# A change to a kernel

A Trainium2 kernel in Tile. Each change is traced through the code before it is run; then its result is given, and at the end why.

## The inputs

From the reference program:

~~~python
D_MODEL = 1024
BATCH = 1
SEQ = 256
DEPTH = 1
N_HEADS = 8
HEAD_DIM = 64
ATTN_WIDTH = N_HEADS * HEAD_DIM
KV_RANK = 128
IDX_HEADS = 8
IDX_DIM = 64
TOPK_MAX = 256
Q_BLOCK = 128
CHUNK = 128
GMLP_GROUPS = 4
GMLP_GROUP_DIM = 128
GMLP_WIDTH = GMLP_GROUPS * GMLP_GROUP_DIM
NUM_BUCKETS = 32
MAX_DISTANCE = 128
N_GROUPS = 4
EXPERTS_PER_GROUP = 8
N_EXPERTS = N_GROUPS * EXPERTS_PER_GROUP
TOP_K_INNER = 2
D_FF_EXPERT = 256
EPS = 1e-6
IN_SIZES = (ATTN_WIDTH, KV_RANK, IDX_HEADS * IDX_DIM, IDX_DIM, IDX_HEADS, GMLP_WIDTH, GMLP_WIDTH, D_MODEL, D_MODEL)
IN_COLS = ATTN_WIDTH + KV_RANK + IDX_HEADS * IDX_DIM + IDX_DIM + IDX_HEADS + 2 * GMLP_WIDTH + 2 * D_MODEL
DEPTH_2 = 2
D_RG = D_MODEL
RG_HEADS = 8
RG_HEAD_DIM = D_RG // RG_HEADS
D_ML = D_MODEL
ML_HEADS = 4
ML_HEAD_DIM = D_ML // ML_HEADS
D_MIX = D_RG + D_ML
D_IN = 2 * D_RG + 3 * D_ML
CONV_WIDTH = 4
RG_C = 8.0
ML_CHUNK = 128
_drawn_inputs = setup_inputs
def setup_inputs(seed=0):
    out = dict(first_inputs(seed))
    for name, value in second_inputs(seed + 1).items():
        if name != "x":
            out[name + "_2"] = value
    return out
def setup_inputs(seed=0):
    import zlib
    import numpy as np
    out = dict(_drawn_inputs(seed))
    spreads = {}
    factors = {'kv_norm_g': 4.859,
     'ln_v_g': 8.0,
     'ln_v_b': 8.0,
     'b_spatial': 8.0,
     'norm2_g': 3.461,
     'router_group_b': 3.947,
     'router_expert_b': 3.647,
     'final_norm_g': 5.505,
     'norm_g_2': 8.0,
     'rg_conv_b_2': 6.334,
     'rg_w_a_2': 3.06,
     'rg_b_a_2': 8.0,
     'rg_b_x_2': 8.0,
     'ml_conv_b_2': 8.0,
     'ml_w_if_2': 8.0,
     'ml_norm_g_2': 8.0,
     'final_g_2': 2.854}
    for name, (base, spread) in spreads.items():
        noise = np.random.default_rng([zlib.crc32(name.encode()), seed]).standard_normal(out[name].shape)
        drawn = base * np.exp(spread * noise) if base else spread * noise
        out[name] = __import__('jax').numpy.asarray(drawn.astype(out[name].dtype))
    for name, factor in factors.items():
        out[name] = (out[name] * factor).astype(out[name].dtype)
    return out
~~~

## The kernel

This version passes the check below. Parts that the changes do not touch are left out, as marked.

~~~python
from contextlib import ExitStack
import numpy as np
import concourse.bass as bass
import concourse.tile as tile
from concourse import mybir
from concourse._compat import with_exitstack
F32 = mybir.dt.float32
F32R = mybir.dt.float32r
I32 = mybir.dt.int32
AF = mybir.ActivationFunctionType
OP = mybir.AluOpType
AX = mybir.AxisListType
P = 128
T = 256
D = 1024
KT = 8
NEXP = 32
CAP = 64
# ... lines 19 to 141 left out
def model(ctx, tc, A, out, dbg=None):
    nc = tc.nc
    V, S, G, TE, SY = nc.vector, nc.scalar, nc.gpsimd, nc.tensor, nc.sync
    cp = ctx.enter_context(tc.tile_pool(name="cp", bufs=1))
    wp = ctx.enter_context(tc.tile_pool(name="wp", bufs=8))
    pp = ctx.enter_context(tc.tile_pool(name="pp", bufs=1, space=bass.MemoryType.PSUM))
    dr = ctx.enter_context(tc.tile_pool(name="dr", bufs=1, space=bass.MemoryType.DRAM))
    uid = [0]
    def nm(s):
        uid[0] += 1
        return f"{s}_{uid[0]}"
    def psum(tag="mm", bufs=4):
        return pp.tile([P, 512], F32, tag=tag, name=nm(tag), bufs=bufs)
    def psum_a():
        return psum("at", 2)
    def psum_t():
        return psum("tp", 2)
    def f32(ap):
        return ap.bitcast(F32)
    def dump(name, ap):
        if dbg is not None and name in dbg:
# ... lines 163 to 167 left out
    SY.dma_start(out=x1[:, 0, :], in_=xr[:, 0, :])
    S.dma_start(out=cst[:, 0:NCFIRST], in_=A["cst"][:, 0:NCFIRST])
    SY.dma_start(out=x1[:, 1, :], in_=xr[:, 1, :])
    S.dma_start(out=vec[:, 0:NFIRST], in_=A["vecs"][:, 0:NFIRST])
# ... lines 172 to 174 left out
    def cc(name):
        o, n = _CST[name]
        return cst[:, o:o + n]
    ident, eps, one, mhalf = cc("ident"), cc("eps"), cc("one"), cc("mhalf")
# ... lines 179 to 181 left out
        SY.dma_start(out=t, in_=A["rows"][0:1, o:o + n].to_broadcast([P, n]))
# ... lines 183 to 185 left out
    V.tensor_scalar(out=onesr, in0=ident, scalar1=0.0, scalar2=1.0, op0=OP.mult, op1=OP.add)
    ones = f32(onesr[:])
    V.tensor_copy(idr, ident[0:4, 0:4])
    def spread(pool, tag, cols, o):
        n = cols.shape[1]
        parts = [pool.tile([P, 4], F32R, tag=f"sp{j}", name=nm("sp"), bufs=2) for j in range(2)]
        V.tensor_copy(parts[0][:, 0:n], cols)
        V.tensor_tensor(out=parts[1][:, 0:n], in0=cols, in1=f32(parts[0][:, 0:n]), op=OP.subtract)
        for j, x in enumerate(parts):
            dg = pool.tile([P, 4, P], F32R, tag=tag, name=nm("dg"), bufs=2)
            G.tensor_tensor(out=dg[:, 0:n], in0=ident.rearrange("p (o t) -> p o t", o=1).to_broadcast([P, n, P]),
                            in1=f32(x[:, 0:n]).rearrange("p (v o) -> p v o", o=1).to_broadcast([P, n, P]), op=OP.mult)
            TE.matmul(o, lhsT=onesr, rhs=dg[:, 0:n].rearrange("p v t -> p (v t)"), start=j == 0, stop=j == 1)
    def wload(src, n, rows=P):
# ... lines 200 to 204 left out
        SY.dma_start(out=v, in_=src)
        return t
    def mm3(o, nk, term, start=True, stop=True, keep=False):
        for k in range(nk):
            lh, ll, rh, rl = term(k)
            pin = tc.keep_in_program_order if keep else lambda r: None
            pin(TE.matmul(o, lhsT=lh, rhs=rh, start=start and k == 0, stop=False))
            pin(TE.matmul(o, lhsT=lh, rhs=rl, start=False, stop=False))
            pin(TE.matmul(o, lhsT=ll, rhs=rh, start=False, stop=stop and k == nk - 1))
    def col_chunk(w, c0, n, kt=KT):
        return wload(w[:, c0:c0 + n].rearrange("(k p) c -> p k c", p=P), kt * n)
    splits = {}
    def split(h, l, src):
        splits[S] = S.activation(out=h, in_=src, func=AF.Copy)
        splits[V] = V.tensor_tensor(out=l, in0=src, in1=f32(h), op=OP.subtract)
    UNIT = 1024
    sp = None
    def split_cols(t, n, w, kt=KT, into=None):
# ... lines 223 to 228 left out
        for k0, c0 in order:
            m = min(w, n - c0)
            h, l = into.pop(0) if into else (sp.tile([P, UNIT], F32R, tag=tag, name=nm(tag)) for tag in ("wh", "wl"))
            hv, lv = (x[:, 0:per * m].rearrange("p (k c) -> p k c", k=per) for x in (h, l))
            src = tv[:, k0:k0 + per, c0:c0 + m]
            split(hv, lv, src)
# ... lines 235 to 246 left out
    def head_scale(i, junk, g2):
        ss, u = sums[:, i], scales[0][:, i, :]
        for n in range(2):
            j = junk[:, 512 * n:512 * n + 512]
            meansq(half(x1, i, n), ss[:, 0, n:n + 1], j, S)
            V.scalar_tensor_tensor(out=j, in0=j, scalar=1.0, in1=g2[n], op0=OP.mult, op1=OP.mult, accum_out=ss[:, 1, n:n + 1])
        V.scalar_tensor_tensor(out=u[:, 0:1], in0=ss[:, 0, 0:1], scalar=EPS, in1=ss[:, 0, 1:2], op0=OP.add, op1=OP.add)
        V.scalar_tensor_tensor(out=u[:, 1:2], in0=u[:, 0:1], scalar=EPS, in1=ss[:, 1, 0:1], op0=OP.mult, op1=OP.add)
        V.tensor_tensor(out=u[:, 1:2], in0=u[:, 1:2], in1=ss[:, 1, 1:2], op=OP.add)
        return rsqrt(u, 0)
    def token_scale(o, acc, j, src, junk, last):
        meansq(src, acc[:, j:j + 1], junk[:, 0:src.shape[1]], S)
        if j == 1:
            r = V.scalar_tensor_tensor(out=o, in0=acc[:, 0:1], scalar=EPS, in1=acc[:, 1:2], op0=OP.add, op1=OP.add)
        elif j:
            r = V.tensor_tensor(out=o, in0=o, in1=acc[:, j:j + 1], op=OP.add)
        if last:
# ... lines 264 to 274 stand in the diff
    def meansq(src, o, junk, eng):
        if eng is S:
            return S.activation(out=junk, in_=src, func=AF.Square, scale=D ** -0.5, accum_out=o)
        else:
            return V.scalar_tensor_tensor(out=junk, in0=src, scalar=1.0 / D, in1=src, op0=OP.mult, op1=OP.mult, accum_out=o)
    def rsqrt(o, e=EPS):
        if e:
            G.tensor_scalar(out=o, in0=o, scalar1=e, scalar2=None, op0=OP.add)
        return G.tensor_tensor(out=o, in0=o, in1=mhalf.to_broadcast(list(o.shape)), op=OP.pow)
    def transpose_to(xn, emit):
        for k2 in range(4):
            pt = psum_a() if k2 % 2 else psum_t()
            for a in range(2):
                k = 2 * k2 + a
                for i in range(2):
                    TE.transpose(pt[:, a * T + i * P:a * T + (i + 1) * P], xn[:, i, k * P:(k + 1) * P], ident)
            for a in range(2):
                emit(2 * k2 + a, pt[:, a * T:(a + 1) * T])
    cact = cp.tile([P, KT], F32, name="cact")
    mods = [cp.tile([P, 16], F32, name=f"mods{l}") for l in range(2)]
# ... lines 295 to 316 stand in the diff
        l, c, a = folds.pop()
        pt = psum_t()
        for j in range(4):
            TE.matmul(pt[:, j:j + 1], lhsT=a[:, j * P:(j + 1) * P], rhs=cc("r32"), start=True, stop=True)
        m = mods[l][:, 4 * c:4 * c + 4]
        V.tensor_tensor(out=m, in0=pt[:, 0:4], in1=vc(f"bad{l}", 4 * c, 4), op=OP.add)
        if c in (2, 3):
            V.scalar_tensor_tensor(out=m, in0=m, scalar=1.0, in1=vc(f"ng{l}", 4 * (c - 2), 4), op0=OP.add, op1=OP.mult)
    lams = [cp.tile([P, 2, 8], F32, name=f"lams{l}") for l in range(2)]
    def lam_consts():
        V.tensor_tensor(out=vc("ng0", 0, 8), in0=vc("ng0", 0, 8), in1=vc("fng", 0, 8), op=OP.mult)
        for l in range(2):
            c8, c9 = lams[l][:, 0], lams[l][:, 1]
            lam = vc(f"lam{l}", 0, 8)
            G.tensor_scalar(out=c8, in0=lam, scalar1=-1.0, scalar2=None, op0=OP.mult)
# ... lines 332 to 344 left out
    for p in range(NP + 1):
        if p < NP:
            gu = [[w[0, 2 * p + q].rearrange("(p k) c -> p k c", k=KT) for w in (A["w_gate"], A["w_up"])] for q in range(2)]
            if p:
                chunks += [(("g", p), [w[:, 4 * hf:4 * hf + 4, :] for w in gu[q]]) for hf in range(2) for q in range(2)]
            else:
                chunks += [(("g", p), [w[:, 2 * j:2 * j + 2, :] for q in range(2) for w in gu[q]]) for j in range(4)]
        if p:
            chunks += [(("d", p - 1), [A["w_down"][0, 2 * (p - 1) + q].rearrange("(f p) c -> p f c", p=P)[:, :, 512 * n:512 * n + 512] for q in range(2)])
# ... lines 354 to 356 left out
    def eload():
# ... lines 358 to 360 left out
        at = nslot[0] % 17
# ... lines 362 to 368 left out
        loaded.setdefault(key, []).append(t)
        o = 0
        for src in parts:
            n = src.shape[1] * src.shape[2]
            tc.keep_in_program_order(SY.dma_start(out=t[:, o:o + n].rearrange("p (a b) -> p a b", a=src.shape[1]), in_=src))
# ... lines 374 to 378 left out
    be = side.enter_context(tc.tile_pool(name="b1e", bufs=1, side="right"))
    with tc.tile_pool(name="b1", bufs=1) as bp, tc.tile_pool(name="sp1", bufs=3) as sp:
# ... lines 381 to 403 left out
        SY.dma_start(out=rb, in_=A["rel_bias"])
        SY.dma_start(out=cs2, in_=A["cst2"])
        SY.dma_start(out=wuk, in_=A["w_uk"][0].rearrange("r h d -> r (h d)"))
        SY.dma_start(out=wuv, in_=A["w_uv"][0].rearrange("r h d -> r (h d)"))
        SY.dma_start(out=cst[:, NCFIRST:], in_=A["cst"][:, NCFIRST:])
        SY.dma_start(out=vec[:, NFIRST:], in_=A["vecs"][:, NFIRST:])
# ... lines 410 to 412 left out
        pt = psum()
# ... lines 414 to 416 left out
        jk = bp.tile([P, 2, D], F32, tag="hl", name="jk")
# ... lines 418 to 429 left out
        hl = bp.tile([P, KT, T], F32R, tag="hl", name="hl")
# ... lines 431 to 437 left out
        pb = psum_t()
        TE.matmul(pb[0:8, 0:256], lhsT=rb, rhs=cs2[:32, 384:640], start=True, stop=True)
        S.activation(out=brow[:, 0:256], in_=pb[0:8, 0:256], func=AF.Copy)
        bd = dr.tile([P, 8, 384], F32, name="bd")
        SY.dma_start(out=bd.rearrange("p h j -> h p j"), in_=brow.rearrange("h (o j) -> h o j", o=1).to_broadcast([8, P, 384]))
# ... lines 443 to 449 left out
        S.activation(out=qiT[:, 0:256], in_=pck[:, 256:512], func=AF.Copy)
        csq = be.tile([P, T], F32, tag="rel", name="csq", bufs=3)
        S.activation(out=csq, in_=pck[:, 0:256], func=AF.Square)
# ... lines 453 to 455 left out
        last = S.activation(out=csd, in_=pms[:, 0:256], func=AF.Sqrt, scale=1.0 / 128, bias=eps)
        with tc.issue_after(last.ins):
            S.activation(out=cact, in_=vc("c", 0, 8), func=AF.Silu)
        V.reciprocal(out=csd, in_=csd)
        ckT = be.tile([P, T], F32, name="ckT")
        V.scalar_tensor_tensor(out=ckT, in0=pck[:, 0:256], scalar=vc("kvg"), in1=csd, op0=OP.mult, op1=OP.mult)
        ps = psum()
        proj(first[1], two(ps))
        S.activation(out=qiT[:, 256:768], in_=ps, func=AF.Copy)
        ps = psum()
        proj(first[2], [(0, 128, ps[:, 0:256]), (128, 72, ps[:72, 256:512])])
        S.activation(out=qiT[:, 768:1024], in_=ps[:, 0:256], func=AF.Copy)
# ... lines 468 to 471 left out
        V.tensor_scalar(out=wiT[64:72, :], in0=ps[64:72, 256:512], scalar1=float(np.float32((8 ** -0.5) * (64 ** -0.5))), scalar2=None, op0=OP.mult)
        wi = be.tile([P, 2, 8], F32, name="wi")
        pt = psum_t()
# ... lines 475 to 478 left out
        for i in range(2):
            n = 128 * (i + 1)
            acc = be.tile([P, n], F32, name=f"acc{i}")
            for j2 in range(2):
                pr = [psum_a(), psum_a()]
# ... lines 484 to 507 left out
        SY.dma_start(out=wsp, in_=A["w_spatial"][0].rearrange("g i j -> i g j"))
# ... lines 509 to 520 left out
        for i in range(2):
            n = 128 * (i + 1)
            s = sc[i]
            for j2 in range(2):
                pr = [psum_a(), psum_a()]
# ... lines 526 to 538 left out
            for h in range(8):
                last = S.activation(out=s[:, h, :], in_=s[:, h, :], func=AF.Exp, bias=mx[:, h:h + 1], accum_out=sm[:, h:h + 1])
# ... lines 541 to 562 left out
        with tc.issue_after(last.ins):
            last = lam_consts()
        side.close()
        we = moe.enter_context(tc.tile_pool(name="we", bufs=5, side="right", reuse_waits="tile"))
        units = [(0, c) for c in range(4)]
# ... lines 568 to 574 left out
        for c in range(2):
            t = col_chunk(w_in, 1736 + 256 * c, 256)
            f = split_cols(t, 256, 256)
            pb = [psum(), psum()]
# ... lines 579 to 602 left out
        G.affine_select(out=wsp, in_=wsp, pattern=[[0, 4], [-1, P]], compare_op=OP.is_ge, fill=0.0, base=0, channel_multiplier=1)
        wsT = ba.tile([P, 512], F32, name="wsT")
        pt = psum_t()
        for g in range(4):
            TE.transpose(pt[:, g * P:(g + 1) * P], wsp[:, g, :], ident)
        S.activation(out=wsT, in_=pt, func=AF.Copy)
# ... lines 609 to 626 left out
        G.tensor_tensor(out=rwv, in0=rwv, in1=vc("n2g", 0, 8).rearrange("p (k o) -> p k o", o=1).to_broadcast([P, KT, 36]), op=OP.mult)
# ... lines 628 to 644 left out
        for q, (w, xh, xl) in enumerate(((A["w_proj_b"][0], gmh, gml), (A["w_proj_a"][0], oh_, ol_))):
            for c in range(2):
                t = wload(w[:, 512 * c:512 * c + 512].rearrange("(k p) c -> p k c", p=P), 2048)
                f = split_cols(t, 512, 256, 4)
                for a2 in range(2):
                    ps = psum()
# ... lines 651 to 657 left out
        mh = bp.tile([P, KT, T], F32R, tag="hh", name="mh")
        ml = bp.tile([P, KT, T], F32R, tag="hl", name="ml")
        for a in range(4):
            s_ = slice(2 * a, 2 * a + 2)
            V.tensor_tensor(out=sg[0][:, s_, :], in0=sg[0][:, s_, :], in1=sg[1][:, s_, :], op=OP.add)
            S.activation(out=mh[:, s_, :], in_=sg[0][:, s_, :], func=AF.Copy)
            V.tensor_tensor(out=ml[:, s_, :], in0=sg[0][:, s_, :], in1=f32(mh[:, s_, :]), op=OP.subtract)
        dump("mergedT", sg[0])
        def out_proj(w, nk, xh, xl, finish, into, between=None, ahead=None, late={}, pieces=1):
            acc = {}
            for i in range(2):
                for n in range(2):
                    m = 512 // (pieces if i and n else 1)
                    for c in range(0, 512, m):
                        acc[i, n, c] = (psum_a() if c else psum())[:, 0:m]
            fs = []
            for k2 in range(nk // 2):
                t = wload(w[k2 * 256:(k2 + 1) * 256, :].rearrange("(k p) c -> p k c", p=P), 2048)
                fs.append(split_cols(t, 1024, 512, 2, into=into() if k2 == nk // 2 - 1 else None))
                if between:
                    between()
                if k2 < nk // 2 - 2:
                    steps = [(2 * k2 + kk, *x) for kk in range(2) for x in acc]
                elif k2 == nk // 2 - 2:
                    before = list(splits.values())
                    continue
                else:
                    steps = [(k, *x) for x in acc for k in range(nk - 4, nk)]
                for k, i, n, c in steps:
                    if ahead and (k, i, n) == (nk - 4, 0, 1):
                        with ExitStack() as st:
                            for x in before:
                                st.enter_context(tc.issue_after(x.ins))
                            ahead()
                    if (k, n, i) in late and not c:
                        late[k, n, i]()
                    ps = acc[i, n, c]
                    mm3(ps, 1, lambda _: (xh(k, i), xl(k, i)) + fs[k // 2](k % 2, 512 * n + c, 512 * n + c + ps.shape[1]),
                        start=k == 0, stop=k == nk - 1, keep=k2 == nk // 2 - 1)
                    if k == nk - 1:
                        finish(i, n, c, ps)
        top.close()
        ro = moe.enter_context(tc.tile_pool(name="ro", bufs=1, side="right", reuse_waits="tile"))
        rbr = row(ro, "rb")
        iota = ro.tile([P, 256], F32, name="iota")
        SY.dma_start(out=iota, in_=A["cst3"])
        r2 = ro.tile([P, 2, 4], F32, name="r2")
        lg = ro.tile([P, 2, 36], F32, name="lg")
        def small(n, name):
            return ro.tile([P, 2, n], F32, name=nm(name))
        prio = cc("prio")
        gmx, gat, gq, pen = small(1, "gmx"), small(4, "gat"), small(1, "gq"), small(4, "pen")
        m8, k8 = small(8, "m8"), small(8, "k8")
        le, tk, key, M, oh1, oh2, ovm = (small(32, x) for x in ("le", "tk", "key", "M", "oh1", "oh2", "ovm"))
        pm, tmp = le, tk
# ... lines 713 to 728 stand in the diff
                r = TE.transpose(pt[:, k * P:(k + 1) * P], x1[:, i, (4 * n + k) * P:(4 * n + k + 1) * P], ident)
                if keep:
                    tc.keep_in_program_order(r)
            V.tensor_copy(h2T[:, i, 4 * n:4 * n + 4, :].rearrange("p k t -> p (k t)"), pt)
        def r_logits(i, n, keep=False):
            if n == 0:
                rlg[i] = psum_a()
            for k in range(4 * n, 4 * n + 4):
                r = TE.matmul(rlg[i][:, 0:36], lhsT=h2T[:, i, k, :], rhs=rwv[:, k, :], start=k == 0, stop=k == KT - 1)
                if keep:
                    tc.keep_in_program_order(r)
            return r
        def r_choice(i):
            V.scalar_tensor_tensor(out=lg[:, i, :], in0=rlg[i][:, 0:36], scalar=r2[:, i, 3:4], in1=rbr, op0=OP.mult, op1=OP.add)
            V.tensor_reduce(out=gmx[:, i, :], in_=lg[:, i, 0:4], axis=AX.X, op=OP.max)
            V.scalar_tensor_tensor(out=gat[:, i, :], in0=lg[:, i, 0:4], scalar=gmx[:, i, :], in1=prio[:, 0:4], op0=OP.is_equal, op1=OP.mult)
            V.tensor_reduce(out=gq[:, i, :], in_=gat[:, i, :], axis=AX.X, op=OP.max)
            V.tensor_scalar(out=pen[:, i, :], in0=gat[:, i, :], scalar1=gq[:, i, :], scalar2=NEG, op0=OP.not_equal, op1=OP.mult)
            V.tensor_tensor(out=le[:, i, :].rearrange("p (g e) -> p g e", g=4), in0=lg[:, i, 4:36].rearrange("p (g e) -> p g e", g=4),
                            in1=pen[:, i, :].rearrange("p (g o) -> p g o", o=1).to_broadcast([P, 4, 8]), op=OP.add)
            V.max(out=m8[:, i, :], in_=le[:, i, :])
            V.scalar_tensor_tensor(out=tk[:, i, :], in0=le[:, i, :], scalar=m8[:, i, 1:2], in1=prio, op0=OP.is_ge, op1=OP.mult)
            V.scalar_tensor_tensor(out=key[:, i, :], in0=le[:, i, :], scalar=m8[:, i, 0:1], in1=tk[:, i, :], op0=OP.is_equal, op1=OP.add)
            V.max(out=k8[:, i, :], in_=key[:, i, :])
# ... lines 753 to 763 stand in the diff
                V.scalar_tensor_tensor(out=tmp[:, i, :], in0=pm[:, i, :], scalar=1.0, in1=oh[:, i, :], op0=OP.mult, op1=OP.mult, accum_out=s4[:, i, j:j + 1])
            return last
        def fin1(i, n, c, ps):
            nonlocal rlast
            w = ps.shape[1]
            xs = half(x1, i, n)[:, c:c + w]
            V.tensor_tensor(out=xs, in0=xs, in1=ps, op=OP.add)
            jk = bp.tile([P, KT, T], F32, tag="sg0", name=nm("jk")).rearrange("p k t -> p (k t)")
# ... lines 772 to 793 stand in the diff
                self.pg = s4
                if g:
                    self.pg = bp.tile([P, 2, 2], F32, tag="pg", name=nm("pg"), bufs=2)
                    with tc.issue_after(last.ins):
                        V.tensor_scalar(out=self.pg, in0=s4[:, :, 0:2], scalar1=-float(256 * g), scalar2=None, op0=OP.add)
                self.oht = bp.tile([P, 2, 256], F32R, tag="sOH", name=nm("oht"), bufs=2)
# ... lines 800 to 803 left out
        def onehot(g):
            s = Slots(g)
            for i in range(2):
                s.half(i)
# ... lines 808 to 816 stand in the diff
        V.tensor_scalar(out=ngm, in0=gmx, scalar1=-1.0, scalar2=None, op0=OP.mult)
        gex, gsum = small(4, "gex"), small(1, "gsum")
        for i in range(2):
            S.activation(out=gex[:, i, :], in_=lg[:, i, 0:4], func=AF.Exp, bias=ngm[:, i, :], accum_out=gsum[:, i, :])
        with tc.issue_after(last.ins):
            for i in range(2):
                V.scalar_tensor_tensor(out=ovm[:, i, :], in0=rank[i][:, 0:32], scalar=float(CAP), in1=M[:, i, :], op0=OP.is_ge, op1=OP.mult)
            gw = small(1, "gw")
            V.reciprocal(out=gw, in_=gsum)
            ee = small(1, "ee")
            V.tensor_tensor(out=ee, in0=m8[:, :, 1:2], in1=m8[:, :, 0:1], op=OP.subtract)
            S.activation(out=ee, in_=ee, func=AF.Exp)
# ... lines 829 to 834 stand in the diff
            xg = [bp.tile([P, KT, P], F32, tag="xg", name=nm("xg"), bufs=3) for _ in range(2)]
            for k2 in range(KT // 2):
                ps = psum()
                for a in range(2):
                    k = 2 * k2 + a
                    n = 0
                    for i in range(2):
                        for part in (h2h, h2l):
                            TE.matmul(ps[:, 256 * a:256 * a + 256], lhsT=part[i][:, k, :], rhs=oht[:, i, :], start=n == 0, stop=n == 3)
                            n += 1
                for q in range(2):
                    for a in range(2):
# ... lines 847 to 850 left out
                        else:
                            S.activation(out=xg[q][:, k, :], in_=o, func=AF.Copy, scale=vc("n2gp", k))
            return xg
        with tc.issue_after(placed.ins):
            xgs = dict(enumerate(gather(oht0)))
        pr = psum_t()
        for i in range(2):
            TE.matmul(pr[:, 0:32], lhsT=ones, rhs=M[:, i, :], start=i == 0, stop=i == 1)
        ovi = bp.tile([1, 1], I32, name="ovi")
        with tc.issue_after(last.ins):
            V.tensor_reduce(out=ovi, in_=pr[0:1, 0:32], axis=AX.X, op=OP.max)
        while folds:
            ada_fold()
        over = nc.values_load(ovi[0:1, 0:1], min_val=0, max_val=2 * T)
        with tc.If(over > CAP):
# ... lines 866 to 868 left out
                V.scalar_tensor_tensor(out=cw[:, i, :], in0=oh2[:, i, :], scalar=s4[:, i, 3:4], in1=tmp[:, i, :], op0=OP.mult, op1=OP.add)
            V.tensor_tensor(out=cw, in0=cw, in1=ovm, op=OP.mult)
            hfT = [bp.tile([P, KT, P], F32, name=nm("hfT"), **at) for at in (dict(tag="xg", bufs=3), dict(tag="bc"))]
            for i in range(2):
# ... lines 873 to 879 stand in the diff
                gus = [psum(), psum()]
# ... lines 881 to 894 stand in the diff
                        TE.transpose(pt[:, f * P:(f + 1) * P], sil[:, f * P:(f + 1) * P], ident)
                    heT = bp.tile([P, T], F32, tag="heT", name=nm("heT"), bufs=2)
                    V.tensor_copy(heT, pt[:, 0:256])
# ... lines 898 to 915 stand in the diff
            wd = loaded["d", pair]
            sil, ohs = hidden.pop(pair)
            pt = psum_t()
            for f in range(2):
                TE.transpose(pt[:, f * P:(f + 1) * P], sil[:, f * P:(f + 1) * P], ident)
            heT = bp.tile([P, T], F32, tag="heT", name=nm("heT"), bufs=2)
            S.activation(out=heT, in_=pt[:, 0:256], func=AF.Copy)
            ys = [(bp if n else ro).tile([P, 2, 512], F32R, tag=f"y{n}", name=nm("ys")) for n in range(2)]
            for n, y in enumerate(ys):
                po = psum()
# ... lines 926 to 929 left out
                S.activation(out=y[:, 0, :], in_=po, func=AF.Copy)
                V.tensor_tensor(out=y[:, 1, :], in0=po, in1=f32(y[:, 0, :]), op=OP.subtract)
            ready.append((ys, ohs))
        def back(then=None):
            ys, ohs = ready.pop()
            for i in range(2):
                for n, y in enumerate(ys):
                    ps = psum()
                    for part in range(2):
                        r = TE.matmul(ps, lhsT=ohs[:, i * P:(i + 1) * P], rhs=y[:, part, :], start=part == 0, stop=part == 1)
# ... lines 940 to 944 left out
        for pair in range(NP):
            eloads(6 * pair + 23)
            ws = loaded["g", pair]
            xg = xgs[pair]
# ... lines 949 to 960 stand in the diff
                    o = q * CAP
                    if pair:
                        w = ws[2 * (k // 4) + q][:].rearrange("p (g k c) -> p g k c", g=2, k=4)[:, :, k % 4, :]
                    else:
                        w = ws[k // 2][:].rearrange("p (q g k c) -> p q g k c", q=2, g=2, k=2)[:, q, :, k % 2, :]
                    r = TE.matmul(gu[64 * q:64 * q + 64, :], lhsT=xg[:, k, o:o + CAP], rhs=w, start=k == 0, stop=k == KT - 1)
# ... lines 967 to 973 stand in the diff
                with tc.issue_after(r.ins) if pair + 1 < NP else ExitStack():
                    back()
            if pair % 2 and pair + 1 < NP:
                xgs[pair + 1], xgs[pair + 2] = gather(onehot((pair + 1) // 2))
# ... lines 978 to 980 left out
        G.tensor_tensor(out=g, in0=g, in1=g, op=OP.mult)
        g2 = [psum_a(), psum_a()]
        for k in range(8):
            TE.matmul(g2[k // 4][:, (k % 4) * P:(k % 4 + 1) * P], lhsT=ident[0:8, k:k + 1].to_broadcast([8, P]), rhs=g, start=True, stop=True)
# ... lines 985 to 988 left out
        last = back(lambda i: i or head_scale(0, jk, g2))
        last = warm(16, last, h2h[0][:, 0:4, :])
        dump("x1m", x1)
    with tc.tile_pool(name="b2", bufs=1, reuse_waits="tile") as bp, tc.tile_pool(name="sp2", bufs=3, reuse_waits="tile") as sp:
# ... lines 993 to 997 left out
        SY.dma_start(out=wif, in_=A["gates"])
        units = []
        def unit():
            if units:
                ada_unit(bp, *units.pop(0))
            else:
                ada_fold()
        class Head:
            def __init__(self, l):
                self.l = l
                self.xn = a8("xn")[:, 0:2 * D].rearrange("p (i d) -> p i d", i=2)
                self.hh, self.hl = fmv(a8("hh", F32R)), fmv(a8("hl", F32R))
                self.pins = [None] * 4
                self.junk = a8("junk")
            def norm(self, *parts):
                r = {}
                for i, n, on in parts or [(i, n, V if n else S) for i in range(2) for n in range(2)]:
                    o, x, u = half(self.xn, i, n), half(x1, i, n), scales[self.l][:, i, 1:2]
                    if on is S:
                        r[0] = S.activation(out=o, in_=x, func=AF.Copy, scale=u)
# ... lines 1018 to 1020 left out
            def transpose(self, i, keep=False):
                self.pt = [psum_t(), psum_a()]
                for k in range(8):
                    r = TE.transpose(self.pt[k // 4][:, k % 4 * P:(k % 4 + 1) * P], self.xn[:, i, k * P:(k + 1) * P], ident)
                    if keep:
                        tc.keep_in_program_order(r)
                self.turned = r
            def evac(self, i):
                m = mods[self.l]
                for k4, pt in enumerate(self.pt):
                    t = self.junk[:, 1024 * i + 512 * k4:1024 * i + 512 * k4 + 512]
                    for k in range(4):
                        kk = 4 * k4 + k
                        o, x = (y[:, k * P:(k + 1) * P] for y in (t, pt))
                        sc, b = m[:, 8 + kk:9 + kk], m[:, kk:kk + 1]
                        if k4:
                            self.pins[0] = S.activation(out=o, in_=x, func=AF.Identity, scale=sc, bias=b)
# ... lines 1038 to 1040 left out
                    h, lo = (x[:, 4 * k4:4 * k4 + 4, i * P:(i + 1) * P] for x in (self.hh, self.hl))
                    if k4:
                        self.pins[0] = S.activation(out=h, in_=t, func=AF.Copy)
                    else:
                        self.pins[1] = V.tensor_copy(h, t)
                    if k4 and self.l and not i:
                        return lambda: V.tensor_tensor(out=lo, in0=t, in1=f32(h), op=OP.subtract)
                    self.pins[2 + k4] = V.tensor_tensor(out=lo, in0=t, in1=f32(h), op=OP.subtract)
# ... lines 1049 to 1052 left out
        head.transpose(0)
        head_scale(1, jk[:, 1024:2048], g2)
        head.evac(0)
        head.norm((1, 0, V), (1, 1, S))
# ... lines 1057 to 1063 stand in the diff
            w_in2 = A["w_in_2"][l]
            dump(f"hT{l}", f32(hhv))
            def tm_product(i, f, after=None):
                o = psum()[:, 0:256]
                for k in range(KT):
                    with tc.issue_after(after.ins) if after and k > 3 else ExitStack():
                        mm3(o, 1, lambda _: (hhv[:, k, i * P:(i + 1) * P], hlv[:, k, i * P:(i + 1) * P]) + f(k, 0, 256),
                            start=k == 0, stop=k == KT - 1)
                return o
            gz0 = bp.tile([P, 2, 256], F32, tag="gz0", name=nm("gz0"))
            for i in range(2):
                S.activation(out=gz0[:, i, :], in_=tm_product(i, heads[l], None if i else head.turned), func=AF.Silu)
            def fm_chunk(c0, evac):
                f = split_cols(col_chunk(w_in2, c0, 256), 256, P)
                ps = psum()
                for a in range(2):
                    mm3(ps[:, 256 * a:256 * a + 256], KT, lambda k: f(k, 128 * a, 128 * a + 128) + (hhv[:, k, :], hlv[:, k, :]))
# ... lines 1081 to 1083 left out
            def padded_chunks(c0, name, wname, bname, out, after=None):
                xv = fmv(a8(name), 259)
                G.memset(xv[:, :, 0:3], 0.0)
                for c in range(4):
                    def ev(ps, c=c):
                        S.activation(out=xv[:, 2 * c:2 * c + 2, 3:259], in_=ps[:].rearrange("p (a t) -> p a t", a=2), func=AF.Copy)
                    if after is None or c > 1:
                        fm_chunk(c0 + 256 * c, ev)
                    else:
                        with ExitStack() as st:
                            for x in after:
# ... lines 1095 to 1097 left out
                    for a in range(2):
                        k = 2 * c + a
                        S.activation(out=o[:, a, :], in_=xv[:, k, 3:259], func=AF.Identity, scale=vc(wname, 24 + k), bias=vc(bname, k))
# ... lines 1101 to 1106 left out
            def xg_out(c):
                ks = slice(2 * c, 2 * c + 2)
                return xg_[:, ks], lambda: split(xgh[:, ks], xgl[:, ks], xg_[:, ks])
            padded_chunks(0, "xr", f"rcw{l}", f"rcb{l}", xg_out, head.pins)
            xch, xcl = fmv(a8("xch", F32R)), fmv(a8("xcl", F32R))
            def xc_out(c):
                t = bp.tile([P, 2, T], F32, tag="wt", name=nm("xc"), bufs=2)
                ks = slice(2 * c, 2 * c + 2)
                def then():
                    og_last[0] = S.activation(out=t, in_=t, func=AF.Silu)
                    split(xch[:, ks], xcl[:, ks], t)
                return t, then
            xm = padded_chunks(2048, "xm", f"mcw{l}", f"mcb{l}", xc_out)
            if l == 0:
                g = wload(A["rows"][0:1, _ROW["fng"][0]:_ROW["fng"][0] + D].to_broadcast([P, D]), D)
                for i in range(2):
                    V.tensor_tensor(out=x1[:, i, :], in0=x1[:, i, :], in1=g[:, 0:D], op=OP.mult)
            c8, c9 = lams[l][:, 0], lams[l][:, 1]
            vv = a8("v")[:, 0:2056].rearrange("p (i h e) -> p i h e", i=2, h=4)
            G.memset(vv[:, :, :, 256:257], 1.0)
            rt, it = fmv(a8("rt")), fmv(a8("it"))
            wr = wp.tile([P, 2048], F32, tag="w", name=nm("w"))
            for q, nmw in enumerate(("rg_w_a_2", "rg_w_x_2")):
# ... lines 1130 to 1239 left out
            def weights():
# ... lines 1241 to 1244 left out
                for h in range(4):
                    pm = psum_t()
                    for j in range(2):
                        TE.matmul(pm[:, 0:256], lhsT=idr[:, h:h + 1].to_broadcast([4, P]), rhs=nMs[j], start=j == 0, stop=j == 1)
                    wt = bp.tile([P, 512], F32, tag="wt", name=nm("wt"), bufs=2)
                    md = bp.tile([P, T], F32, tag="ht", name=nm("md"), bufs=2)
                    V.tensor_tensor(out=md.rearrange("p (i t) -> p i t", i=2), in0=pm[:, 0:256].rearrange("p (i t) -> p i t", i=2),
                                    in1=cc("mdiag").rearrange("p (o t) -> p o t", o=1).to_broadcast([P, 2, P]), op=OP.add)
# ... lines 1253 to 1256 left out
            def outputs():
                for h in range(4):
                    ps = [psum_a(), psum_t()]
# ... lines 1260 to 1268 left out
                    for i in range(2):
# ... lines 1270 to 1272 left out
                        S.activation(out=jt, in_=hv, func=AF.Square, scale=1.0 / 16, accum_out=sq8[:, 2 * h + i:2 * h + i + 1])
# ... lines 1274 to 1278 left out
            mh_, ml_ = a8("mh", F32R), a8("ml", F32R)
            mhv, mlv = fmv(mh_), fmv(ml_)
            def emit_m(k, pt):
                S.activation(out=mhv[:, k, :], in_=pt, func=AF.Copy, scale=vc(f"mlg{l}", k))
                V.scalar_tensor_tensor(out=mlv[:, k, :], in0=pt, scalar=vc(f"mlg{l}", k), in1=f32(mhv[:, k, :]), op0=OP.mult, op1=OP.subtract)
# ... lines 1284 to 1286 left out
            for c, then in enumerate((weights, outputs, lambda: transpose_to(hs, emit_m), lambda: None)):
                def ev(ps, c=c):
                    hs_ = slice(2 * c, 2 * c + 2)
                    t = bp.tile([P, 2, T], F32, tag="wt", name=nm("rz"), bufs=2)
                    S.activation(out=t, in_=ps[:].rearrange("p (a t) -> p a t", a=2), func=AF.Silu)
                    V.tensor_tensor(out=t, in0=t, in1=th[:, hs_], op=OP.mult)
                    S.activation(out=rhv[:, hs_], in_=t, func=AF.Copy)
                    V.tensor_tensor(out=rlv[:, hs_], in0=t, in1=f32(rhv[:, hs_]), op=OP.subtract)
# ... lines 1295 to 1300 left out
                else:
                    first = []
                    fm_chunk(1024, first.append)
# ... lines 1304 to 1307 left out
            o = _ROW[f"bga{l}"][0]
            SY.dma_start(out=gb[:, 0:D], in_=A["rows"][0:1, o:o + D].to_broadcast([P, D]))
            for n in range(2):
                pb = psum_t()
# ... lines 1312 to 1318 stand in the diff
                SY.dma_start(out=gr[:, 0:D], in_=A["rows"][0:1, _ROW["fg"][0]:_ROW["fg"][0] + D].to_broadcast([P, D]))
                fss = bp.tile([P, 2, 4], F32, tag="fss", name=nm("fss"))
            def final(i):
                u = fss[:, i, 3:4]
                for n in range(2):
# ... lines 1324 to 1326 left out
                    else:
                        S.activation(out=xs, in_=xs, func=AF.Copy, scale=u)
                    (S, SY)[n].dma_start(out=orr[:, i, 512 * n:512 * n + 512], in_=xs)
            def fin2(i, n, c, ps):
                w = ps.shape[1]
                cs = slice(512 * n + c, 512 * n + c + w)
                last = n and c + w == 512
# ... lines 1334 to 1340 left out
                if l:
                    token_scale(fss[:, i, 3:4], fss[:, i], n + c // 256, xs, fj, last)
                    V.tensor_tensor(out=xf[:, i, cs], in0=xs, in1=gr[:, cs], op=OP.mult)
                    if last:
                        final(i)
                else:
                    if i and n and not c:
                        head.rest = head.evac(0)
                    r = token_scale(scales[1][:, i, 1:2], sums[:, i].rearrange("p a n -> p (a n)"), n + c // 256, xs, head.junk[:, 1024 * i:], last)
                    if i and last:
                        with tc.issue_after(r.ins):
                            head.rest()
                    if last:
                        head.norm((i, 0, V), (i, 1, S))
            out_proj(A["w_out_2"][l], 16,
# ... lines 1356 to 1362 left out
_RAW = ["x", "w_in", "w_uk", "w_uv", "rel_bias", "w_spatial", "w_proj_a", "w_proj_b", "w_out", "w_gate", "w_up", "w_down",
# ... lines 1364 to 1368 left out
    a["rows"] = pack_rows(i)
    a["gates"] = pack_gates(i)
    a["cst"], a["cst2"], a["cst3"] = constants()
    return a
# ... lines 1373 to 1379 stand in the diff
    with tile.TileContext(nc, schedule_with_timeline_sim=True) as tc:
        model(tc, aps, out)
    r = run_bass_kernel_spmd(nc, [{f"in_{k}": v for k, v in arrays.items()}], core_ids=[0])
    return r.results[0]["out_0"]
~~~

## The check

Each version is built for the chip and then run in the instruction-level simulator with its race detector on. The run must end, and the outputs must be finite and agree with the reference within bounds. A version can fail by a data race, a semaphore race, a deadlock, NaN or inf, wrong values, a read of memory that it has not written, or a refusal by the build. The simulator fills memory that was never written with NaN and refuses most reads of bytes that still belong to an earlier tile. Tile gives a tile its slot at its first write; tiles of one tag take their slots in the order in which the code first writes them, while other ready work may be reordered; a deadlock over slots is found when the kernel is built.

## Change 1, to the kernel above

~~~diff
--- before.py
+++ after.py
@@ -264,11 +264,13 @@
             rsqrt(o, 0)
             return r
     heads = {}
-    def warm(n, after, x):
+    def warm(n, after, x, keep=False):
         pt = psum_t()
         with tc.issue_after(after.ins):
             for _ in range(n):
                 r = TE.matmul(pt, lhsT=onesr, rhs=x, start=True, stop=True)
+                if keep:
+                    tc.keep_in_program_order(r)
         return r
     def head_load(l):
         heads[l] = split_cols(col_chunk(A["w_in_2"][l], 4096, 256), 256, 256, into=wtiles())
@@ -295,22 +297,28 @@
     def ada_load(l, c):
         return [wload(A["w_ada_2"][l][hf * 512:(hf + 1) * 512, c * 512:(c + 1) * 512].rearrange("(k p) c -> p k c", p=P), 2048) for hf in range(2)]
     def ada_unit(pool, l, c, ws=None, a=None):
+        acc = psum()
+        for hf, w in enumerate(ws or ada_load(l, c)):
+            r = ada_mm(acc, w, hf)
+        if ws is None:
+            ada_fold()
+        ada_end(pool, l, c, acc, a)
+        return r
+    def ada_mm(acc, w, hf, pin=lambda r: r):
+        for k in range(4):
+            r = pin(TE.matmul(acc[32 * k:32 * k + 32, :], lhsT=cact[:, hf * 4 + k:hf * 4 + k + 1].to_broadcast([P, 32]), rhs=w[:, k * 512:(k + 1) * 512],
+                              start=hf == 0, stop=hf == 1))
+        return r
+    def ada_end(pool, l, c, acc, a=None):
         if a is None:
             a = pool.tile([P, 512], F32, tag="ada", name=nm("ada"), bufs=2)
-        acc = psum()
-        for hf, w in enumerate(ws or ada_load(l, c)):
-            for k in range(4):
-                r = TE.matmul(acc[32 * k:32 * k + 32, :], lhsT=cact[:, hf * 4 + k:hf * 4 + k + 1].to_broadcast([P, 32]), rhs=w[:, k * 512:(k + 1) * 512],
-                              start=hf == 0, stop=hf == 1)
         S.activation(out=a, in_=acc, func=AF.Copy)
-        if ws is None:
-            ada_fold()
         if c < 4:
             folds.append((l, c, a))
         else:
             gates.append(a)
-        return r
     folds, gates = [], []
+    nexts = [(1, c) for c in range(4)]
     def ada_fold():
         if not folds:
             return
@@ -713,16 +721,12 @@
         s4 = ro.tile([P, 2, 4], F32, name="s4")
         h2T = bp.tile([P, 2, KT, P], F32, tag="sg1", name="h2T")
         rlg, rank, rlast = {}, {}, None
-        h2h, h2l, h2 = {}, {}, {}
+        h2h, h2l = ([ro.tile([P, KT, P], F32R, name=f"h2{x}{i}") for i in range(2)] for x in "hl")
         def x1k(i):
             return x1[:, i, :].rearrange("t (p k) -> t k p", k=KT)
-        def r_tokens(i, pool):
-            h2[i] = pool.tile([P, D], F32, tag=f"y{i}", name=nm("h2"))
-            h2h[i], h2l[i] = (pool.tile([P, KT, P], F32R, name=f"h2{x}{i}") for x in "hl")
-            h2k = h2[i].rearrange("t (k p) -> t k p", k=KT)
-            S.activation(out=h2h[i], in_=x1k(i), func=AF.Copy, scale=r2[:, i, 3:4])
-            S.activation(out=h2k, in_=x1k(i), func=AF.Copy, scale=r2[:, i, 3:4])
-            V.tensor_tensor(out=h2l[i], in0=h2k, in1=f32(h2h[i][:]), op=OP.subtract)
+        def r_tokens(i, n):
+            c = slice(64 * n, 64 * n + 64)
+            split(h2h[i][:, :, c], h2l[i][:, :, c], x1k(i)[:, :, c])
         def r_transpose(i, n, keep=False):
             pt = psum_t()
             for k in range(4):
@@ -753,11 +757,12 @@
             V.tensor_scalar(out=M[:, i, :], in0=key[:, i, :], scalar1=k8[:, i, 1:2], scalar2=None, op0=OP.is_ge)
             for j, oh in enumerate((oh1, oh2)):
                 V.tensor_scalar(out=oh[:, i, :], in0=key[:, i, :], scalar1=k8[:, i, j:j + 1], scalar2=None, op0=OP.is_equal)
-        def r_place(i):
+        def r_place(i, keep=False):
             pr = rank[i] = psum_a()
+            pin = tc.keep_in_program_order if keep else lambda r: r
             if i:
-                TE.matmul(pr[:, 0:32], lhsT=ones, rhs=M[:, 0, :], start=True, stop=False)
-            last = TE.matmul(pr[:, 0:32], lhsT=cc("upper"), rhs=M[:, i, :], start=not i, stop=True)
+                pin(TE.matmul(pr[:, 0:32], lhsT=ones, rhs=M[:, 0, :], start=True, stop=False))
+            last = pin(TE.matmul(pr[:, 0:32], lhsT=cc("upper"), rhs=M[:, i, :], start=not i, stop=True))
             V.tensor_tensor(out=pm[:, i, :], in0=pr[:, 0:32], in1=cc("base"), op=OP.add)
             V.scalar_tensor_tensor(out=pm[:, i, :], in0=pr[:, 0:32], scalar=float(CAP), in1=pm[:, i, :], op0=OP.is_lt, op1=OP.mult)
             for j, oh in enumerate((oh1, oh2)):
@@ -772,22 +777,40 @@
             token_scale(r2[:, i, 3:4], r2[:, i], n + c // 256, xs, jk, n and c + w == 512)
             if (i, n) == (1, 0):
                 r_choice(0)
-                r_tokens(0, ro)
+            if not i:
+                r_tokens(0, n)
+            if i and n and c == 0:
+                r_tokens(1, 0)
             if i and n and c + w == 512:
-                r_transpose(1, 1)
-                rlast = r_logits(1, 1)
-                r_place(0)
+                pin = tc.keep_in_program_order
+                a = [psum(), psum()]
+                ada_mm(a[0], aws[0][0], 0, pin)
+                r_transpose(1, 1, True)
+                ada_mm(a[0], aws[0][1], 1, pin)
+                rlast = r_logits(1, 1, True)
+                for hf in range(2):
+                    ada_mm(a[1], aws[1][hf], hf, pin)
+                r_choice(1)
+                r_tokens(1, 1)
+                for j in range(2):
+                    ada_end(ro, *nexts.pop(0), a[j])
         late = {(6, 0, 1): lambda: [r_transpose(0, n, True) for n in range(2)],
                 (7, 0, 1): lambda: [r_logits(0, n, True) for n in range(2)],
+                (4, 1, 1): lambda: r_place(0, True),
                 (6, 1, 1): lambda: r_transpose(1, 0, True),
                 (7, 1, 1): lambda: r_logits(1, 0, True)}
+        aws = []
+        def between():
+            if len(splits_done) == 3:
+                aws.extend(ada_load(*u) for u in nexts[:2])
+            splits_done.append(0)
+        splits_done = []
         def into1():
             return [tuple(t4(tag, nm("wo"), F32R) for tag in tags) for tags in (("qT", "qiT"), ("KT", "Vt"))]
-        out_proj(A["w_out"][0], 8, lambda k, i: mh[:, k, i * P:(i + 1) * P], lambda k, i: ml[:, k, i * P:(i + 1) * P], fin1, into1, late=late, pieces=2)
+        out_proj(A["w_out"][0], 8, lambda k, i: mh[:, k, i * P:(i + 1) * P], lambda k, i: ml[:, k, i * P:(i + 1) * P], fin1, into1, between, late=late, pieces=2)
         dump("x1", x1)
     with moe, tc.tile_pool(name="mo", bufs=1, reuse_waits="tile") as bp:
         mo = bp
-        r_tokens(1, bp)
         eloads(17)
         class Slots:
             def __init__(self, g):
@@ -808,9 +831,9 @@
             return s.oht
         slots = Slots(0)
         slots.half(0)
-        warm(6, rlast, h2h[0][:, 0:4, :])
-        r_choice(1)
-        last = r_place(1)
+        warm(4, rlast, h2h[0][:, 0:4, :], True)
+        last = r_place(1, True)
+        warm(6, rlast, h2h[0][:, 0:4, :], True)
         oht0 = slots.oht
         placed, last = last, slots.half(1)
         ngm = small(1, "ngm")
@@ -829,6 +852,7 @@
             den = small(1, "den")
             V.tensor_scalar(out=den, in0=ee, scalar1=1.0, scalar2=None, op0=OP.add)
             V.reciprocal(out=den, in_=den)
+            V.tensor_tensor(out=gw, in0=gw, in1=r2[:, :, 3:4], op=OP.mult)
             V.tensor_tensor(out=s4[:, :, 2:3], in0=gw, in1=den, op=OP.mult)
             V.tensor_tensor(out=s4[:, :, 3:4], in0=s4[:, :, 2:3], in1=ee, op=OP.mult)
         def gather(oht):
@@ -873,7 +897,7 @@
                 for k4 in range(2):
                     pt = psum_t()
                     for k in range(4):
-                        TE.transpose(pt[:, k * P:(k + 1) * P], h2[i][:, (4 * k4 + k) * P:(4 * k4 + k + 1) * P], ident)
+                        TE.transpose(pt[:, k * P:(k + 1) * P], x1k(i)[:, 4 * k4 + k, :], ident)
                     for k in range(4):
                         V.tensor_scalar(out=hfT[i][:, 4 * k4 + k, :], in0=pt[:, k * P:(k + 1) * P], scalar1=vc("n2gp", 4 * k4 + k), scalar2=None, op0=OP.mult)
             for e in range(NEXP):
@@ -881,14 +905,14 @@
                 for g, w in enumerate((A["w_gate"], A["w_up"])):
                     for kq in range(4):
                         wf = bp.tile([P, 2, FF], F32, tag="sOH", name=nm("wf"), bufs=2)
-                        G.dma_start(out=wf, in_=w[0, e].rearrange("(p k) c -> p k c", k=KT)[:, 2 * kq:2 * kq + 2, :])
+                        SY.dma_start(out=wf, in_=w[0, e].rearrange("(p k) c -> p k c", k=KT)[:, 2 * kq:2 * kq + 2, :])
                         for i in range(2):
                             for k in (2 * kq, 2 * kq + 1):
                                 TE.matmul(gus[i][:, 256 * g:256 * g + 256], lhsT=hfT[i][:, k, :], rhs=wf[:, k % 2, :], start=k == 0, stop=k == KT - 1)
                 heTs = []
                 for i, gu in enumerate(gus):
                     sil = bp.tile([P, T], F32, tag="sil", name=nm("sil"), bufs=2)
-                    S.activation(out=sil, in_=gu[:, 0:256], func=AF.Silu)
+                    S.activation(out=sil, in_=gu[:, 0:256], func=AF.Silu, scale=r2[:, i, 3:4])
                     V.scalar_tensor_tensor(out=sil, in0=gu[:, 256:512], scalar=cw[:, i, e:e + 1], in1=sil, op0=OP.mult, op1=OP.mult)
                     pt = psum_t()
                     for f in range(2):
@@ -898,18 +922,21 @@
                     heTs.append(heT)
                 for n in range(4):
                     wf = bp.tile([P, 2, 256], F32, tag="sOH", name=nm("wf"), bufs=2)
-                    G.dma_start(out=wf, in_=A["w_down"][0, e].rearrange("(f p) c -> p f c", p=P)[:, :, 256 * n:256 * n + 256])
+                    SY.dma_start(out=wf, in_=A["w_down"][0, e].rearrange("(f p) c -> p f c", p=P)[:, :, 256 * n:256 * n + 256])
                     for i in range(2):
                         po = psum()
                         for f in range(2):
                             TE.matmul(po[:, 0:256], lhsT=heTs[i][:, f * P:(f + 1) * P], rhs=wf[:, f, :], start=f == 0, stop=f == 1)
                         xs = x1[:, i, 256 * n:256 * n + 256]
                         V.tensor_tensor(out=xs, in0=xs, in1=po[:, 0:256], op=OP.add)
-        bc = bp.tile([P, 4, T], F32, name="bc")
+        bc = bp.tile([P, 5, T], F32, name="bc")
         for i in range(2):
             pb = psum_t()
             spread(bp, "sOH", s4[:, i, :], pb)
-            S.activation(out=bc[:, :, i * P:(i + 1) * P], in_=pb[:].rearrange("p (v t) -> p v t", v=4), func=AF.Copy)
+            S.activation(out=bc[:, 0:4, i * P:(i + 1) * P], in_=pb[:].rearrange("p (v t) -> p v t", v=4), func=AF.Copy)
+        pb = psum_t()
+        spread(bp, "sOH", r2[:, :, 3], pb[:, 0:256])
+        S.activation(out=bc[:, 4, :], in_=pb[:, 0:256], func=AF.Copy)
         hidden = {}
         ready = []
         def down(pair):
@@ -949,12 +976,13 @@
             slot = cc("slot")[:, pair:pair + 1]
             oa = bp.tile([P, T], F32, tag="oa", name=nm("oa"))
             ohs = bp.tile([P, T], F32R, tag="ohs", name=nm("ohs"), bufs=3)
-            wsl = bp.tile([P, 2], F32, tag="wsl", name=nm("wsl"), bufs=2)
+            wsl = bp.tile([P, 3], F32, tag="wsl", name=nm("wsl"), bufs=2)
             for j in range(2):
                 V.scalar_tensor_tensor(out=oa, in0=bc[:, j, :], scalar=slot, in1=bc[:, 2 + j, :], op0=OP.is_equal, op1=OP.mult, accum_out=wsl[:, j:j + 1])
             V.tensor_tensor(out=wsl[:, 0:1], in0=wsl[:, 0:1], in1=wsl[:, 1:2], op=OP.add)
             V.tensor_scalar(out=oa, in0=bc[:, 0, :], scalar1=slot, scalar2=None, op0=OP.is_equal)
             V.scalar_tensor_tensor(out=ohs, in0=bc[:, 1, :], scalar=slot, in1=oa, op0=OP.is_equal, op1=OP.add)
+            V.scalar_tensor_tensor(out=oa, in0=f32(ohs[:]), scalar=1.0, in1=bc[:, 4, :], op0=OP.mult, op1=OP.mult, accum_out=wsl[:, 2:3])
             gu = psum_a()
             for k in range(KT):
                 for q in range(2):
@@ -967,7 +995,7 @@
                     if pair < 2 and k + q:
                         tc.keep_in_program_order(r)
             sil = bp.tile([P, T], F32, tag="sil", name=nm("sil"), bufs=2)
-            S.activation(out=sil, in_=gu[:, 0:256], func=AF.Silu)
+            S.activation(out=sil, in_=gu[:, 0:256], func=AF.Silu, scale=wsl[:, 2:3])
             V.scalar_tensor_tensor(out=sil, in0=gu[:, 256:512], scalar=wsl[:, 0:1], in1=sil, op0=OP.mult, op1=OP.mult)
             hidden[pair] = sil, ohs
             if pair > 1:
@@ -1057,7 +1085,7 @@
         head.transpose(1)
         head.evac(1)
         with tc.issue_after(last.ins):
-            ada_unit(bp, 1, 0)
+            ada_unit(bp, *nexts.pop(0))
         for l in range(_L2):
             hhv, hlv, su = head.hh, head.hl, scales[l]
             units += [(l, 4), (l, 5)]
@@ -1312,7 +1340,7 @@
                 TE.matmul(pb, lhsT=cc("r32").to_broadcast([P, P]), rhs=gates.pop(0), start=True, stop=True)
                 V.tensor_tensor(out=gb[:, 512 * n:512 * n + 512], in0=pb, in1=gb[:, 512 * n:512 * n + 512], op=OP.add)
             if l == 0:
-                units += [(1, 1), (1, 2), (1, 3)]
+                units += nexts
                 head = Head(1)
             else:
                 gr, fj, xf = a8("gr"), a8("fj"), a8("xf")[:, 0:2 * D].rearrange("p (i d) -> p i d", i=2)
@@ -1373,7 +1401,7 @@
 def kernel(**inputs):
     import concourse.bacc as bacc
     from concourse.bass_utils import run_bass_kernel_spmd
-    nc = bacc.Bacc("TRN2", target_bir_lowering=False, num_devices=1)
+    nc = bacc.Bacc("TRN2", target_bir_lowering=False, num_devices=1, dynamic_dma_scratch_size=1024)
     arrays = prepare(inputs)
     aps = {k: nc.dram_tensor(f"in_{k}", v.shape, mybir.dt.from_np(v.dtype), kind="ExternalInput").ap() for k, v in arrays.items()}
     out = nc.dram_tensor("out_0", (1, T, D), F32, kind="ExternalOutput").ap()
~~~

### Trace

1. The hunks in order.
 - `warm` gains `keep`, which pins its matmuls in program order.
 - `ada_unit` splits into `ada_mm` (PE, accumulator tag "mm") and `ada_end` (ACT copy, list append). `nexts = [(1, c)...]` is new.
 - `h2h`, `h2l` become four `ro` tiles [P, 8, 128] F32R. `h2` goes. `r_tokens(i, n)` now splits unscaled x1 over 64 columns.
 - `r_place` gains `keep`.
 - `fin1`, `late` and `between` are rewritten: two ada units run inside out_proj's last finish, and `r_choice(1)` and `r_tokens(1, 1)` move there.
 - The `mo` block loses `r_tokens(1, bp)`, and the warm/place order changes.
 - `gw` is multiplied by r2[..3].
 - The overflow branch reads `x1k(i)[:, 4*k4+k, :]`, issues DMAs on SY and scales Silu by r2.
 - `bc` grows to 5 rows and `spread` gets n=2. `wsl` grows to 3 columns, with an extra accumulation and a scaled Silu.
 - `nexts.pop(0)` and `units += nexts` replace the literals.
 - `dynamic_dma_scratch_size=1024` is added.

2. Layout of `r_tokens`. `x1k(i)` is `"t (p k) -> t k p"` with k=8, so element [t, k, p] is x1[t, 8p+k]. Columns c = 64n..64n+63 of p read x1 columns 512n to 512n+511. That is exactly half n, so `r_tokens(0, 0)` at finish (0,0) reads only the finished half. The old code wrote the same h2h layout, so gather's `part[i][:, k, :]` as lhsT gives partition p for feature 8p+k. This matches w_gate's `"(p k) c -> p k c"`.

3. Is each half complete when split? In `fin1` i=0 has m=512, and pieces=2 applies only to (1,1), giving c=0 and c=256. `r_tokens(0, n)` follows the add for (0, n). At (1,1,c=0) the call is `r_tokens(1, 0)`, reading columns 0..511, finished at (1,0). At (1,1,256) `r_tokens(1, 1)` reads 512..1023, and both pieces are done by then. All four halves are written. Tile tracks RAW dependencies on x1.

4. Scaling. Formerly h2 = x1·r, with r = r2[:, i, 3]. Now gather gives raw x1 times n2gp, per slot. gate = r·raw, so Silu with `scale=wsl[:, 2:3]` is right if wsl2 is the slot token's r. The up part is raw, multiplied by wsl0, the sum of s4[2] and s4[3] weights. `gw*r` puts r into s4[2], and s4[3] = s4[2]·ee inherits it. So the product is Silu(r g)·(r·w·u), as required. Precision: x1 is split into hi and lo as before, and scale only shifts.

5. Does anything else read gw or s4[2:4] and double the factor? In the overflow branch `cw` uses s4[..3] (and presumably s4[..2] in an omitted line), so cw contains r. `sil = gu_up*cw*Silu(scale=r2 * g)`: correct with hfT now raw. hfT: `x1k(i)[:, 4*k4+k, :]` is [t, p] with stride 8, transposed to [p, t]: feature 8p+k. The old h2 used `h2k = h2.rearrange("t (k p) -> t k p")`, so block k held the same. Equal.

6. In the branch, x1 is updated by `xs = xs + po` while hfT was read first. hfT is complete for both i before the expert loop, so the ordering holds. Yet gather and the main path also use h2h, saved in `ro` before. After the branch x1 is not read as h2. `f32` matmul and transpose dtype: x1 F32, ident F32. A stride of 32 bytes on the transpose's stationary or moving operand is legal; the step is within the partition.

7. wsl2. is about wsl2; `ohs` = (bc1==slot) + (bc0==slot): one-hot per slot. `V.scalar_tensor_tensor(out=oa, in0=f32(ohs[:]), scalar=1.0, in1=bc[:, 4, :], ..., accum_out=wsl[:, 2:3])`. Slot capacity assigns one token per slot partition, so the sum is that r. For an empty slot it is 0, giving Silu(0)=0. Does `oa` clobber something live? It is read by the ohs instruction just before, then overwritten: WAR on the same engine, tracked. accum_out is written to a fresh column.

8. bc row 4. `spread(bp, "sOH", r2[:, :, 3], pb[:, 0:256])`: cols has shape [P, 2], n=2. Parts use `[:, 0:n]`. dg[:, 0:2] gives rhs [P, 256], and output pb[:, 0:256] matches. Row v is token set i=v, so columns i*128+t match the bc layout. The subtract takes in0 with stride 4, which is fine. `to_broadcast([P, n, P])` uses n. The second operand to GpSimd is SBUF. The sOH tag has bufs=2; is [P,4,P] F32R equal to the existing size? It is 2048 bytes as before. Rotation: two more first writes, of tiles whose predecessors are read by earlier matmuls. But `oht0` also lives under tag "sOH" with two buffers. For i=0,1 four dg tiles were already cycled through after oht0, whose last read is gather(oht0), printed earlier. The new ones cycle onto dg tiles only. Closed.

9. psum "tp" bufs 2: a third pb is requested after the first two; its slot frees at the ACT copy of the earlier pb. No cycle: those copies wait for their own matmuls, and `bc`'s first write also for the slot of tag "bc", which `hfT[1]` held in the branch before.

10. PSUM in `fin1`: tag "mm" has 4 banks. In out_proj `acc` holds (0,0),(0,1),(1,0),(1,1,0) from psum(), which is all four, and (1,1,256) from psum_a(). In the final phase steps run one accumulator at a time. At finish (1,1,256), `a = [psum(), psum()]` takes the slots of the first two acc tiles, (0,0) and (0,1). Their last readers are the V adds in fin1 for i=0, emitted long before. The pinned PE matmuls wait on those, with no dependence backwards.

11. "at" tag, 2 banks, in writing order. First writes in order of emission: acc(1,1,256) is first written at k=0, since the steps loop `for x in acc` includes it in the first k2. It holds one "at" bank until its fin1 add. Then rlg[0] is written at late (7,0,1), first "at" tile after it: second bank. The next "at" tile is rank[0] from `r_place(0, True)` at late (4,1,1), which needs a slot. Candidate holders: acc(1,1,256), which cannot release until its later pinned matmuls, and rlg[0], which is released by `r_choice(0)`'s first instruction. Does r_choice(0) come before? It runs in fin1 at (1,0), before the (1,1) steps. Key order: steps for x=(1,1,0) with k=4 come first; (4,1,1) in `late` is keyed `(k, n, i)`. So n=1, i=1 fires at k=4 of (1,1,0), after finish(1,0). Good: r_choice(0) is already emitted, and M[:,0] and rlg[0] are read.

12. Then the late keys (6,1,1) and (7,1,1): k=6, n=1, i=1 is r_transpose(1,0), and k=7 is r_logits(1,0), which takes rlg[1] from "at". Holders now are acc(1,1,256) and rank[0]. rank[0] must be freed by its readers: the two V ops of r_place(0) on pm, and later ovm: `in0=rank[i][:, 0:32]` in the `for i in range(2)` loop of the mo block, `V.scalar_tensor_tensor(out=ovm[:, i, :], in0=rank[i][:, 0:32], ...)`. That read is after the slots work, so rank[0] stays held until then.

13. So at late (7,1,1) the pinned matmul of r_logits(1,0) first-writes rlg[1] in "at" with both banks held. acc(1,1,256) needs its own pinned k=4..7 matmuls, which come after the (1,1,0) steps, hence after this pinned one (`keep=k2 == nk // 2 - 1` pins mm3). rank[0] needs the ovm read, which sits behind `tc.issue_after(last.ins)` where last = slots.half(1), fed by r_place(1), whose M[:,1] needs r_choice(1), which reads rlg[1]. Is the rank[0] read truly late? Question: was the old order different? Before, r_place(0) came after r_logits(1,1), when acc(1,1,256) was already read by fin1; the banks were then rlg[1] and rank[0], and rank[1] replaced rlg[1] after r_choice(1). The old count never exceeded two. The new one does.

14. Check the (1,1,256) bank again: `acc[i, n, c] = (psum_a() if c else psum())[:, 0:m]`, with `m = 512 // (pieces if i and n else 1)` = 256 and c in 0, 256. One psum_a tile, written at k=0 in `steps = [(2 * k2 + kk, *x) ... for x in acc]` and last read by fin1 at c=256. The order in acc is (1,1,0) then (1,1,256), so it is live across (7,1,1). `(k, n, i) in late and not c` triggers only for c=0. So three "at" tiles, acc, rank[0] and rlg[1], need two banks at once. `psum_a` is `psum("at", 2)`, and tags are 4+2+2 banks of the 8 available.

15. Can rlg[1]'s write wait without blocking? It waits for a release of acc or rank[0]. acc's release needs matmuls pinned behind it. rank[0]'s release needs ovm, after rank[1]'s placement through M[:,1] and rlg[1]. Could rank[0]'s ovm read be reordered early? `slots.half(1)` needs s4[:,1], written by r_place(1), and `with tc.issue_after(last.ins)` ties ovm behind it on V. Both paths cycle. Is the key tuple right? `late` entry is `(4, 1, 1)`, nk=8, and last-phase k runs `range(nk - 4, nk)` = 4..7, so it fires.

16. Remaining places. `between` gets four calls; the fourth has len 3 and loads four w tiles before the fin. `units += nexts` adds (1,2),(1,3) after three pops: with (1,0),(1,1) in fin1 and (1,2) by `ada_unit(bp, *nexts.pop(0))`, only (1,3) remains. folds reach `while folds`. The scratch size change affects gpsimd DMA; the printed ones moved to SY. The ro growth of h2 tiles is a move of 4096-byte tiles; no total can be formed.

17. Weighing. The `r_place(0, True)` at (4,1,1) holds an "at" bank until ovm, while the split accumulator holds the other, and pinned r_logits(1,0) needs a third. This is certain on every schedule and would be found when the kernel is built. No other fault was found. The forecast is a deadlock over slots.

Verdict before the run: it deadlocks (chance of passing: 7 in 100).

### Result

The version deadlocked.

~~~text
DeadlockException: Deadlock detected!
Tile at_299_2186 (needed by I-2187, InstMatmult from kernel.py::741) is waiting for a slot of tag 'at' of pool 'pp' (bufs=2); all of that tag's slots are held by at_262_1971, at_297_2165.
If the tiles on a line above must be live at the same time, raise bufs= for their tag or give some of them another tag.
  line 1408, in kernel: with tile.TileContext(nc, schedule_with_timeline_sim=True) as tc:
~~~

## Trying a fix

Steps 11 to 15 found this: at_299_2186 is rlg[1], needed by I-2187; at_262_1971 is the acc piece at c=256, at_297_2165 is rank[0]. With bufs=2, one cure is to release rank[0] early, so the ovm read moves into r_place.

~~~diff
--- before.py
+++ after.py
@@ -766,4 +766,5 @@
             V.tensor_tensor(out=pm[:, i, :], in0=pr[:, 0:32], in1=cc("base"), op=OP.add)
             V.scalar_tensor_tensor(out=pm[:, i, :], in0=pr[:, 0:32], scalar=float(CAP), in1=pm[:, i, :], op0=OP.is_lt, op1=OP.mult)
+            V.scalar_tensor_tensor(out=ovm[:, i, :], in0=pr[:, 0:32], scalar=float(CAP), in1=M[:, i, :], op0=OP.is_ge, op1=OP.mult)
             for j, oh in enumerate((oh1, oh2)):
                 V.scalar_tensor_tensor(out=tmp[:, i, :], in0=pm[:, i, :], scalar=1.0, in1=oh[:, i, :], op0=OP.mult, op1=OP.mult, accum_out=s4[:, i, j:j + 1])
@@ -843,6 +844,4 @@
             S.activation(out=gex[:, i, :], in_=lg[:, i, 0:4], func=AF.Exp, bias=ngm[:, i, :], accum_out=gsum[:, i, :])
         with tc.issue_after(last.ins):
-            for i in range(2):
-                V.scalar_tensor_tensor(out=ovm[:, i, :], in0=rank[i][:, 0:32], scalar=float(CAP), in1=M[:, i, :], op0=OP.is_ge, op1=OP.mult)
             gw = small(1, "gw")
             V.reciprocal(out=gw, in_=gsum)
~~~

All three printed reads of rank[0] now stand in r_place(0), needing only M[:, 0] and its matmul. Its bank therefore frees before rlg[1] is written, while acc keeps the other: two at once. The ovm tile comes from ro, already allocated, so no space is added. A left-out reader of rank, or a fault hidden behind the deadlock, such as the smaller DMA scratch or the new pinned order, remains the risk. Chance of passing: 77 in 100.

The patched version passed the check.

The run confirms that moving both `ovm` reads into `r_place` removes the slot cycle and that nothing hidden behind it fails the check; it tested no other hunk alone, and the patched version was not run on a chip. The patch cures the fault. It gives up `issue_after(last.ins)` for both reads, so they may precede slot work on the Vector engine. "already allocated" is loose: `ovm` now takes its slot earlier, at this first write.

## Why change 1 failed

A tile takes its slot at its first write, as stated under the check, and keeps it until its last access. Where all of that tag's slots are held by such tiles, and the last access of each of them can run only after the waiting write, none of these slots is therefore ever freed. Before change 1 the same late `ovm` read was harmless: `r_place(0)` ran after `r_logits(1, 1)` at the last finish, when `fin1` had already added the split accumulator.

On a chip. The build stops while the instructions are being ordered, so no program exists and nothing reaches a chip.

The trace in hindsight. The forecast was right, and by the reported cause; steps 12 to 14 decided it.

Step 16 is false where it says "`units += nexts` adds (1,2),(1,3)". Two pops in `fin1` and one in `ada_unit(bp, *nexts.pop(0))` leave only (1,3), as its own sentence then says. Step 11 is false in a detail where it says that `M[:,0]` is read: `r_choice(0)` writes `M[:, 0, :]`, and `r_place(0)` is its first printed reader. The slot count does not turn on it.

Steps 13 and 15 rest on the left-out body of `slots.half` for what `last` is; step 5 guesses an omitted `cw` line, and step 7 takes one token per slot as given. The first result settles the slot question. The patched version keeps the new scaling and passed the check with it.

To carry over. When a change moves the first write of a tile earlier, find that tile's last reader too. At each later first write of the tag, count the tiles whose last access cannot come before it; with the new tile they must not exceed `bufs`.
